# A change to a kernel

A Trainium2 kernel in raw Bass. Each change is traced through the code before it is run; then its result is given, and at the end why.

## The inputs

From the reference program:

~~~python
D_MODEL = 1024
BATCH = 1
SEQ = 512
DEPTH = 1
MEM_LEN = 256
CONV_W = 512
CONV_WIDTH = 3
ATT_HEADS = 8
ATT_DH = 64
ATT_W = ATT_HEADS * ATT_DH
MOBA_BLOCK = 256
MOBA_TOPK = 3
Q_CHUNK = 16
MEM_HEADS = 4
MEM_DH = 128
MEM_W = MEM_HEADS * MEM_DH
NUM_BUCKETS = 32
MAX_EXACT = NUM_BUCKETS // 2
MAX_DISTANCE = 1024
D_FF = 2816
FFN_CONV_WIDTH = 3
N_BRANCHES = 3
RMS_EPS = 1e-6
NEG = -1e30
IN_SPLITS = [CONV_W, CONV_W, CONV_W, ATT_W, ATT_W, ATT_W, MEM_W, D_MODEL, D_MODEL, D_MODEL]
IN_COLS = sum(IN_SPLITS)
IN_OFFSETS = list(np.cumsum(IN_SPLITS)[:-1])
HG_HEADS = 4
HG_DK = 128
HG_DV = 128
HG_WIDTH = HG_HEADS * HG_DV
SA_HEADS = 4
SA_DH = 64
SA_WIDTH = SA_HEADS * SA_DH
MEM_DH_2 = 64
MEM_WIDTH = MEM_HEADS * MEM_DH_2
MIX_WIDTH = HG_WIDTH + SA_WIDTH + MEM_WIDTH
IDX_HEADS = 8
IDX_DH = 64
TOPK_MAX = 256
N_MEM = 256
D_FF_2 = -(-8 * D_MODEL // (3 * 256)) * 256
CHUNK = 64
Q_BLOCK = 128
EPS = 1e-6
IN_WIDTH = sum(IN_SIZES)
f32 = jnp.float32
def setup_inputs(seed=0):
    out = dict(first_inputs(seed))
    for name, value in second_inputs(seed + 1).items():
        if name != "x":
            out[name + "_2"] = value
    return out
def setup_inputs(seed=0):
    import zlib
    import numpy as np
    out = dict(_drawn_inputs(seed))
    spreads = {}
    factors = {'g_mem': 7.573,
     'b_gate': 8.0,
     'ffn_conv_b': 5.857,
     'norm_mix_2': 6.531,
     'norm_mem_2': 41.967,
     'norm_ffn_2': 16.492,
     'hg_out_gain_2': 21.643,
     'sa_q_gain_2': 141.559,
     'sa_k_gain_2': 97.483,
     'mem_q_gain_2': 37.76,
     'mem_k_gain_2': 46.289}
    for name, (base, spread) in spreads.items():
        noise = np.random.default_rng([zlib.crc32(name.encode()), seed]).standard_normal(out[name].shape)
        drawn = base * np.exp(spread * noise) if base else spread * noise
        out[name] = __import__('jax').numpy.asarray(drawn.astype(out[name].dtype))
    for name, factor in factors.items():
        out[name] = (out[name] * factor).astype(out[name].dtype)
    return out
~~~

## The kernel

This version passes the check below. Parts that the changes do not touch are left out, as marked.

~~~python
import math
from contextlib import ExitStack
import numpy as np
import concourse.bass as bass
from concourse import mybir
F32 = mybir.dt.float32
F32R = mybir.dt.float32r
U8 = mybir.dt.uint8
ACT = mybir.ActivationFunctionType
ALU = mybir.AluOpType
AX = mybir.AxisListType
P = 128
D = 1024
KT = D // P
S = 512
# ... lines 16 to 69 left out
LOWS = [("mem", KT), ("x", KT), ("turn_mem", 4), ("turn_att", 4), ("conv", 4), ("merged", KT), ("ffn", KT),
        ("mem_2", KT), ("x_2", KT), ("turn_mix", KT), ("ffn_2", KT)]
# ... lines 72 to 76 left out
NORM_SUMS = {"mix": 8, "ffn": 16, "down": 32, "x_2": 40, "ffn_2": 52}
IW_SCALE = IDXH ** -0.5 * 64 ** -0.5
class Slot:
    def __init__(self, bank, before, ready, load, per=0, ready_per=0):
        self.bank, self.before, self.ready, self.load = bank, before, ready, load
        self.per, self.ready_per = per, ready_per
def plan_banks():
# ... lines 84 to 97 left out
    def loop(name, banks, times, ends, loads):
        own = [b for c, b in enumerate(banks) if c not in ends]
        for c, b in enumerate(banks):
            if c in ends:
                slot[name, c] = Slot(b, used[b] + banks[:c].count(b), ends[c] + 1, ends[c], banks.count(b), loads)
            else:
                earlier = [x for e, x in enumerate(banks[:c]) if e not in ends].count(b)
                slot[name, c] = Slot(b, used[b] + banks[:c].count(b), told[b] + earlier + 1, None, banks.count(b),
                                     own.count(b))
# ... lines 107 to 140 left out
    norm("ffn")
# ... lines 142 to 146 left out
    norm("x_2")
# ... lines 148 to 171 left out
    norm("ffn_2")
# ... lines 173 to 175 left out
class Chain:
    def __init__(self, engine, sem):
        self.engine, self.sem, self.n, self.add = engine, sem, 0, 0
    def __call__(self, ins):
        ins.then_inc(self.sem, 1)
        self.n += 1
        self.engine.wait_ge(self.sem, self.n + self.add)
    def enter(self, i, per):
        self.start, self.per, self.add = self.n, per, i * per
    def leave(self, times):
        assert self.n - self.start == self.per, (self.n - self.start, self.per)
        self.n += self.per * (times - 1)
        self.add = 0
def build(nc, A, out):
    slot = plan_banks()
    ctx = ExitStack()
    with ctx:
# ... lines 193 to 205 left out
        diag = at("diag", 102 * K, [TT, P])
# ... lines 207 to 209 left out
        ident = at("ident", small + 2816, [P])
        ones = at("ones", small + 3328, [P])
        st = at("st", small + 3840, [6, 16])
# ... lines 213 to 301 left out
        mem_tok_in, x_tok_in, tok_sums, mean_ready = (sem(x_) for x_ in ("mem_tok_in", "x_tok_in", "tok_sums",
                                                                         "mean_ready"))
        x_in, vec_in, const_in, onehot_in = (sem(x_) for x_ in ("x_in", "vec_in", "const_in", "onehot_in"))
        mem2_in, mask_in = sem("mem2_in"), sem("mask_in")
        set_up = sem("set_up")
        act_step, dve_step = sem("act_step"), sem("dve_step")
# ... lines 308 to 310 left out
        diag_ready = sem("diag_ready")
# ... lines 312 to 352 left out
        def _(sp):
# ... lines 354 to 389 left out
            sp.dma_start(ident[:, :], A["ident"]).then_inc(const_in, 16)
# ... lines 391 to 418 left out
        def _(pool):
# ... lines 420 to 435 left out
            pool.wait_ge(bank_free[slot["spread", "x_2"].bank], turn(("spread", "x_2")) + 1)
# ... lines 437 to 449 left out
        def _(act):
            link = Chain(act, act_step)
# ... lines 452 to 472 left out
            def root(width, sem_in, value):
                act.wait_ge(sem_in, value)
                nc.scalar.activation(st[:, 1, 0:width], st[:, 0, 0:width], ACT.Sqrt).then_inc(root_ready, 1)
            def norm_root(name, tokens):
                root(tokens // P, bank_free[7], turn(("sum", name)) + 1)
            def raised(hi, src, gain, j):
                nc.scalar.activation(hi, src, ACT.Copy, scale=vcol(gain, j)).then_inc(rounded, 1)
            def keep_rms(name, dst, tokens=S):
                ready(("spread", name))
                frees(("spread", name), nc.scalar.activation(dst[:, 0:tokens], B(("spread", name))[:, 0:tokens],
                                                             ACT.Copy))
            def tokens_out(name, dst, first=0, count=TT):
                for t in range(first, first + count):
                    ready((name, t))
                    frees((name, t), nc.scalar.activation(dst(t), B((name, t))[:, 0:COLS], ACT.Copy,
                                                          scale=st[:, 5, t % TT:t % TT + 1]))
# ... lines 489 to 492 left out
            def attention(kind, count, between=None):
                rb, tb = (row, pT) if kind in ("mem", "att") else (row_2, pT_2)
                for s in range(count + LAG):
# ... lines 496 to 504 left out
                    if s < count:
# ... lines 506 to 520 left out
            def head_root(width):
                n["heads"] += 1
                root(width, heads_ms, n["heads"])
# ... lines 524 to 526 left out
            nc.scalar.activation(st[:, 4, 15:16], ones[:, 0:1], ACT.Sqrt)
# ... lines 528 to 540 left out
            def token_squares(src, count, first):
                for t in range(count):
                    ins = nc.scalar.activation(src[:, t, :], src[:, t, :], ACT.Square,
                                               accum_out=st[:, 4, first + t:first + t + 1])
# ... lines 545 to 549 left out
            for j in range(KT):
                raised(h_hi[:, j, :], x[:, j, :], "g_pre_mix", j)
                if j == 1:
                    root(MT, mean_ready, 1)
# ... lines 554 to 561 left out
            for m in range(2):
                for t in (2 * m, 2 * m + 1):
                    ready(("mem_v", t))
                    frees(("mem_v", t), nc.scalar.activation(mv[:, t % 2, m * COLS:(m + 1) * COLS],
                                                             B(("mem_v", t))[:, 0:COLS], ACT.Copy,
                                                             scale=st[:, 5, 8 + t % 2:9 + t % 2]))
            root(TT, mean_ready, 2)
# ... lines 569 to 575 left out
            def value_tiles(s):
                if s % 2 == 0 and 2 <= s <= 16:
                    tokens_out("v", lambda t: v[:, t % 4, t // 4 * COLS:(t // 4 + 1) * COLS], first=s // 2 - 1, count=1)
# ... lines 579 to 586 left out
            def conv_loads(s):
                if s in CONV_STEPS:
                    round_w(FIRST["cc"] + 2 + CONV_STEPS.index(s))
# ... lines 590 to 623 left out
            norm_root("ffn", S)
            keep_rms("ffn", rms)
# ... lines 626 to 675 left out
            for t in range(4):
                ready(("mem_kv_2", t))
                dst = km_tok if t < 2 else vm
                frees(("mem_kv_2", t), nc.scalar.activation(dst[:, t % 2, :], B(("mem_kv_2", t))[:, 0:M], ACT.Copy,
                                                            scale=st[:, 5, 10 + t % 2:11 + t % 2]))
# ... lines 681 to 685 left out
            norm_root("x_2", S)
            keep_rms("x_2", rms)
# ... lines 688 to 692 left out
            for t in range(TT):
                ins = nc.scalar.activation(iw[:, t, :], B(("iw", 0))[:, t * IDXH:(t + 1) * IDXH], ACT.Copy,
                                           scale=st[:, 5, 4 + t:5 + t])
# ... lines 696 to 730 left out
            link(nc.scalar.activation(abs_z[:, :], abs_z[:, :], ACT.Exp, scale=-1.0))
# ... lines 732 to 741 left out
            for lv in range(LEVELS):
# ... lines 743 to 752 left out
                for t in range((LEVEL_PRODUCTS[lv - 1] if lv else 0) // KT, LEVEL_PRODUCTS[lv] // KT):
                    name, i = LEVEL_LOADS[t // 4], t % 4
                    dst = (tok[0], tok[1], tok[0], sv)[t // 4]
                    tokens_out(name, lambda t: dst[:, t, :], first=i, count=1)
# ... lines 757 to 767 left out
            for t in range(LEVEL_PRODUCTS[LEVELS - 1] // KT, 16):
                tokens_out("sv", lambda t: sv[:, t, :], first=t % 4, count=1)
# ... lines 770 to 775 left out
            def value_gate_tail(s):
                if s % 2 == 0 and 2 <= s <= 16:
                    if s == 2:
                        ready((("level", LEVELS - 1), 1))
                    tokens_out("hi", lambda t: v_hg[:, t % 4, t // 4 * COLS:(t // 4 + 1) * COLS], first=s // 2 - 1,
                               count=1)
                if s % 2 == 0 and 18 <= s <= 32:
# ... lines 783 to 786 left out
                    half_ = st[:, 5, 12 + t % TT:13 + t % TT]
                    nc.scalar.activation(g_tok[t // TT][:, t % TT, :],
                                         B(("hg", t))[:, 0:COLS], ACT.Copy, scale=half_)
                    if t >= 2:
                        act.wait_ge(gate_done, t - 1)
                    ins = nc.scalar.activation(th[t % 2][:, :], B(("hg", t))[:, 0:COLS], ACT.Tanh, scale=half_)
# ... lines 793 to 822 left out
            norm_root("ffn_2", S)
            keep_rms("ffn_2", rms)
# ... lines 825 to 841 left out
                up_2_turn("up_2", i)
            for m in range(2, 12):
                round_w(FIRST["down_2"] + m)
        @block.vector
        def _(dve):
            link = Chain(dve, dve_step)
            n = {"sum": 0, "root": 0, "low": 0, "heads": 0}
            def ready(key, i=None):
                dve.wait_ge(*completion(key, i))
            def frees(key, ins):
                ins.then_inc(bank_free[slot[key].bank], 1)
            def wait_free(key, i=None):
                dve.wait_ge(bank_free[slot[key].bank], turn(key, i) + 1)
            def split_w(m, i=None, per=0):
                if i is None and m >= NLOADS:
                    return
                dve.wait_ge(hi_ready, m + 1 if i is None else m + 1 + per * i)
                nc.vector.tensor_tensor(w_lo[m % 2][:, :], raw[m % 2][:, :], w_hi[m % 2][:, :].bitcast(F32),
                                        ALU.subtract).then_inc(lo_ready, 1)
            def split_part(m, part):
                if part == 0:
                    dve.wait_ge(hi_ready, m + 1)
                cut = slice(part * SLOT // 2, (part + 1) * SLOT // 2)
                ins = nc.vector.tensor_tensor(w_lo[m % 2][:, cut], raw[m % 2][:, cut],
                                              w_hi[m % 2][:, cut].bitcast(F32), ALU.subtract)
                if part == 1:
                    ins.then_inc(lo_ready, 1)
            def add_squares(first, tokens=S, into=None):
                into = ssq if into is None else into
                src = square[n["sum"] % 2][:, 0:tokens]
                dve.wait_ge(squared, n["sum"] + 1)
                if first:
                    nc.vector.tensor_copy(into[:, 0:tokens], src).then_inc(summed, 1)
                else:
                    dve.wait_ge(summed, n["sum"])
                    nc.vector.tensor_tensor(into[:, 0:tokens], into[:, 0:tokens], src, ALU.add).then_inc(summed, 1)
# ... lines 878 to 890 stand in the diff
                frees(("sum", name), nc.vector.tensor_scalar(st[:, 0, 0:width], B(("sum", name))[:, 0:width],
                                                             1.0 / D, EPS, ALU.mult, ALU.add))
                wait_free(("sum", name))
                inverse_root(width)
                if extra:
                    nc.vector.tensor_copy(st[:, 5, 10:12], st[:, 2, tokens // P:width]).then_inc(rms_col, 1)
                if keep is not None:
                    ins = nc.vector.tensor_copy(st[:, 5, keep:keep + tokens // P], st[:, 2, 0:tokens // P])
                    if name == "x_2":
# ... lines 900 to 908 stand in the diff
                nc.vector.tensor_tensor(lo, src, hi.bitcast(F32), ALU.subtract).then_inc(split, 1)
                if key is not None:
                    dve.wait_ge(split, n["low"])
                    dve.sem_inc(bank_free[slot[key].bank], 1)
            def low_gained(lo, src, gain, hi, j):
                n["low"] += 1
                dve.wait_ge(rounded, n["low"])
                nc.vector.scalar_tensor_tensor(out=lo, in0=src, scalar=vcol(gain, j), in1=hi.bitcast(F32),
                                               op0=ALU.mult, op1=ALU.subtract).then_inc(split, 1)
            def residual(name, src, gain, next_gain, tiles, between=None):
                spread = B(("spread", name))[:, :]
                ready(("spread", name))
                for j in tiles:
                    ins = nc.vector.scalar_tensor_tensor(out=src(j), in0=src(j), scalar=vcol(gain, j), in1=spread,
                                                         op0=ALU.mult, op1=ALU.mult)
                    if j == KT - 1:
                        frees(("spread", name), ins)
                        wait_free(("spread", name))
                    else:
                        link(ins)
                    nc.vector.tensor_tensor(x[:, j, :], x[:, j, :], src(j), ALU.add).then_inc(x_ready, 1)
                    if j > 1:
                        low_gained(h_lo[:, j - 1, :], x[:, j - 1, :], next_gain, h_hi[:, j - 1, :], j - 1)
                        add_squares(False)
                    if j == 0:
                        low_gained(h_lo[:, j, :], x[:, j, :], next_gain, h_hi[:, j, :], j)
                        add_squares(True)
                    if between is not None:
                        between(j)
                if j == KT - 1:
                    low_gained(h_lo[:, j, :], x[:, j, :], next_gain, h_hi[:, j, :], j)
                    add_squares(False)
            def times_rms(name, loads, dst, scale=None):
                for m in range(loads):
                    split_w(FIRST[name] + m + 1)
                    for t in (2 * m, 2 * m + 1):
                        ready((name, t))
# ... lines 946 to 954 left out
            def attention(kind, count, bias_of, dst, between=None):
                rb = row if kind in ("mem", "att") else row_2
                for s in range(count + LAG + 1):
                    if s < count:
                        w = UNIT0[kind] + s
                        _, h, i, keys = UNITS[w]
                        ready(("S", w))
                        S_ = B(("S", w))[:, 0:keys]
                        scale = 1.0
                        if UNITS[w][0] in ("mem", "mem_2"):
                            link(nc.vector.reduce_max(mx[:, w % 8, 0:1], S_, AX.X))
                            scale = MDH ** -0.5 if kind == "mem" else 1.0
                        else:
                            if w >= NLP:
                                ready(("T", w - NLP))
                            frees(("S", w), nc.vector.tensor_tensor_reduce(
                                out=rb[w % NLP][:, 0:keys], in0=S_, in1=bias_of(h, i), scale=1.0, scalar=-3e38,
                                op0=ALU.add, op1=ALU.max, accum_out=mx[:, w % 8, 0:1]))
                            wait_free(("S", w))
                        nc.vector.tensor_scalar(mx[:, w % 8, 1:2], mx[:, w % 8, 0:1], -scale, None, ALU.mult
                                                ).then_inc(neg_max, 1)
                    if s >= LAG + 1:
                        w = UNIT0[kind] + s - LAG - 1
                        _, h, i, keys = UNITS[w]
                        dve.wait_ge(exp_ready, w + 1)
                        link(nc.vector.reciprocal(mx[:, w % 8, 3:4], mx[:, w % 8, 2:3]))
                        ready(("O", w))
                        d = dst(h, i) if kind != "mem_2" else dst(h, i, UNITS[w][0])
                        frees(("O", w), nc.vector.tensor_scalar(d, B(("O", w))[:, 0:d.shape[-1]], mx[:, w % 8, 3:4],
                                                                None, ALU.mult))
                    if between is not None:
                        between(s)
            def turned(name, tiles, hi, lo):
                for j in tiles:
                    low_part(lo(j), B((name, j))[:, :], hi(j), (name, j))
            def token_norm(tokens, first, keep):
                count = tokens // P
                dve.wait_ge(tok_sums, 1 + keep_of.index(keep))
                nc.vector.tensor_scalar(st[:, 0, 0:count], st[:, 4, first:first + count], 1.0 / D, EPS, ALU.mult, ALU.add
# ... lines 994 to 1002 stand in the diff
                low_gained(mn_lo[:, j, :], memT[:, j, :], "g_mem", mn_hi[:, j, :], j)
                if j in (1, KT // 2):
                    part_ = int(j > 1)
                    cut = slice(part_ * SLOT // 2, (part_ + 1) * SLOT // 2)
                    dve.wait_ge(hi_ready if part_ else hi_half, 1)
                    nc.vector.tensor_tensor(w_lo[0][:, cut], raw[0][:, cut], w_hi[0][:, cut].bitcast(F32), ALU.subtract
                                            ).then_inc(lo_ready if part_ else lo_half, 1)
            split_w(1)
            dve.wait_ge(const_in, 16)
            token_norm(M, 8, 8)
            for j in range(KT):
                low_gained(h_lo[:, j, :], x[:, j, :], "g_pre_mix", h_hi[:, j, :], j)
                if j == 1:
                    split_w(2)
                if j == 5:
                    split_w(3)
                    dve.wait_ge(bank_free[6], turn(("spread", "mem")) + 1)
                    for t in (2, 3, 0, 1):
                        ready(("mem_k", t))
                        frees(("mem_k", t), nc.vector.tensor_tensor(mk[:, t, :], B(("mem_k", t))[:, 0:M], rms_mem[:, :],
                                                                    ALU.mult))
            split_w(4)
            token_norm(S, 10, 0)
            split_w(5)
            wait_free(("spread", "x"))
            for t in range(4):
                ready(("qm", t))
                normal("qm", t, qm[:, t, :])
                if t == 1:
                    split_w(6)
            split_w(FIRST["v"] + 1)
            attention("mem", MHEADS * TT, None, lambda h, i: o_tok[:, i, h * MDH:(h + 1) * MDH],
                      between=lambda s: s in (8, 9) and split_part(FIRST["q"], s - 8))
            turned("turn_mem", range(4), lambda j: br_hi[:, 8 + j, :], lambda j: br_lo[:, 8 + j, :])
            times_rms("q", 2, lambda t: q[:, t, :], DH ** -0.5)
            for m in range(2):
                split_w(FIRST["k"] + m + 1)
# ... lines 1040 to 1049 left out
            def conv_branch(s):
                for part_ in range(2):
                    if s - part_ in CONV_STEPS:
                        split_part(FIRST["cc"] + 2 + CONV_STEPS.index(s - part_), part_)
                if s - 1 in CONV_TILE[4:8]:
                    t = CONV_TILE.index(s - 1) - 4
                    link(nc.vector.tensor_scalar(cy[:, t, :], u[:, t % 2, :], vcol("conv_mix_w", 8 + t), None, ALU.mult))
                    for back in (1, 2):
                        link(nc.vector.scalar_tensor_tensor(
                            out=cy[:, t, back:], in0=u[:, t % 2, 0:S - back], scalar=vcol("conv_mix_w", 4 * (2 - back) + t),
                            in1=cy[:, t, back:], op0=ALU.mult, op1=ALU.add))
                if s not in CONV_TILE:
                    return
                part_, t = divmod(CONV_TILE.index(s), 4)
# ... lines 1064 to 1066 left out
                elif part_ == 1:
                    wait_free(("cc", t))
                    link(nc.vector.tensor_tensor(cc[:, t, :], cc[:, t, :], rms[:, :], ALU.mult))
# ... lines 1070 to 1072 left out
                else:
                    link(nc.vector.tensor_tensor(cy[:, t, :], cy[:, t, :], rms[:, :], ALU.mult))
                    ready(("cb", t))
                    frees(("cb", t), nc.vector.tensor_tensor(cy[:, t, :], B(("cb", t))[:, :], cy[:, t, :], ALU.mult))
            attention("att", HEADS * TT, toeplitz, lambda h, i: o_tok[:, i, h * DH:(h + 1) * DH], between=conv_branch)
            turned("turn_att", range(4), lambda j: br_hi[:, 4 + j, :], lambda j: br_lo[:, 4 + j, :])
            for t in range(4):
                low_part(br_lo[:, t, :], cy[:, t, :], br_hi[:, t, :])
            dve.wait_ge(split, n["low"])
            for t in range(4):
                nc.vector.memset(merged[:, 2 * t:2 * t + 2, :], 0.0).then_inc(merge_add, 1)
            with dve.Fori(0, 3) as i:
                link.enter(i, 8)
                for half in range(2):
                    for m in range(3):
                        split_w(FIRST["branch"] + 3 * half + m + 1, i, 6)
                        for t in range(2 * m, 2 * m + 2) if m < 2 else ():
                            dve.wait_ge(merge_add, 1 + 4 * half + t + 8 * i)
                            ready(("branch", 8 * half + t), i)
                            normal("branch", 8 * half + t, gate[:, t, :])
                    for t in range(4):
                        c = 8 * half + 4 + t
                        dve.wait_ge(gated, 4 * half + t + 1 + 8 * i)
                        ready(("branch", c), i)
                        link(nc.vector.tensor_tensor(part[t % 2][:, :], B(("branch", c))[:, :], gate[:, t, :],
                                                     ALU.mult))
                        dve.sem_inc(bank_free[4 + t], 1)
                        dve.wait_ge(merge_add, 4 + 4 * half + t + 8 * i)
                        nc.vector.tensor_tensor(merged[:, 4 * half + t, :], merged[:, 4 * half + t, :],
                                                part[t % 2][:, :], ALU.add).then_inc(merge_add, 1)
            link.leave(3)
            for j in range(KT):
                low_part(br_lo[:, j, :], merged[:, j, :], br_hi[:, j, :])
            for m in range(4):
                split_w(FIRST["w_out"] + m + 1)
                for j in (2 * m, 2 * m + 1):
                    add_squares(j == 0)
            norm_scale("mix", S)
# ... lines 1111 to 1118 stand in the diff
            def up_turn(name, i=None):
                it = 0 if i is None else i + 1
                for m in range(2):
                    if i is not None:
                        split_w(FIRST["up"] + m + 4, i, 2)
                    elif m:
                        split_w(FIRST["up"] + 3)
                    for c in (2 * m, 2 * m + 1):
                        ready((name, c), i)
                        normal(name, c, tap[c % 2][:, :])
                    for c in (2 * m, 2 * m + 1):
                        wait_free((name, c), i)
                        dve.wait_ge(seed, 4 * it + (c + 1))
                        col = VEC["ffn_conv_w"] + c % 2 + (FT if m else 0)
                        link(nc.vector.scalar_tensor_tensor(
                            out=y[c][:, 1:], in0=tap[c % 2][:, 0:S - 1],
                            scalar=vec[:, bass.ds(2 * it + (col + 2 * FT), 1)], in1=y[c][:, 1:], op0=ALU.mult,
                            op1=ALU.add))
                        nc.vector.scalar_tensor_tensor(
                            out=y[c][:, 2:], in0=tap[c % 2][:, 0:S - 2], scalar=vec[:, bass.ds(2 * it + col, 1)],
                            in1=y[c][:, 2:], op0=ALU.mult, op1=ALU.add).then_inc(conv_done, 1)
                    dve.wait_ge(conv_done, 4 * it + (2 * m + 2))
                for c in range(2):
                    dve.wait_ge(act_gate, 2 * it + (c + 1))
                    nc.vector.tensor_tensor(y[2 + c][:, :], y[2 + c][:, :], y[c][:, :], ALU.mult).then_inc(prod, 1)
                for c in range(2):
                    dve.wait_ge(a_up, 2 * it + (c + 1))
                    nc.vector.tensor_tensor(a_lo[:, bass.ds(1024 * it + 512 * c, 512)], y[2 + c][:, :],
                                            a_hi[:, bass.ds(1024 * it + 512 * c, 512)].bitcast(F32), ALU.subtract
                                            ).then_inc(a_down, 1)
            up_turn("up_first")
            with dve.Fori(0, FT // 2 - 1) as i:
                link.enter(i, 4)
                up_turn("up", i)
            link.leave(FT // 2 - 1)
            dve.wait_ge(a_down, FT + 2)
            for g in range(4):
                for m in range(3):
                    if 3 * g + m + 2 <= 12:
                        split_w(FIRST["down"] + 3 * g + m + 2)
                    if m:
                        j = 2 * g + m - 1
                        low_gained(mn2_lo[:, j, :], mem2T[:, j, :], "norm_mem_2", mn2_hi[:, j, :], j)
                        add_squares(j == 0, M, ssq_mem)
                for j in (2 * g, 2 * g + 1):
                    add_squares(j == 0)
            norm_scale("down", S, extra=M)
            split_w(FIRST["mem_kv_2"] + 1)
            dve.wait_ge(bank_free[3], turn(("down", 3), 1) + 1)
            def between(j):
                if j == 0:
                    split_w(FIRST["iq"])
                if j == 2:
                    split_w(FIRST["iq"] + 1)
            out_tile = lambda j: down[:, j * S:(j + 1) * S]
# ... lines 1174 to 1181 stand in the diff
                dve.wait_ge(heads_sq, n["heads"])
                heads = lambda a: a[:, :, :].rearrange("p t (h d) -> p (t h) d", d=64)
                link(nc.vector.tensor_reduce(st[:, 0, 0:width], heads(sq), AX.X, ALU.add))
                link(nc.vector.tensor_scalar(st[:, 0, 0:width], st[:, 0, 0:width], 1.0 / 64, EPS, ALU.mult, ALU.add))
                dve.sem_inc(heads_ms, 1)
                inverse_root(width)
                nc.vector.tensor_tensor(heads(src), heads(src), st[:, 2, 0:width].unsqueeze(2)
                                        .to_broadcast([P, width, 64]), ALU.mult).then_inc(heads_norm, 1)
            wait_free(("spread", "x_2"))
            for t in range(4):
                ready(("iq", t))
                normal("iq", t, iq[:, t, :])
            head_norm(km_tok, km_sq, M)
            link(nc.vector.memset(ik[0][64:P, :], 0.0))
            link(nc.vector.memset(ik[1][0:64, :], 0.0))
            ready(("ik", 0))
            link(nc.vector.tensor_tensor(ik[0][0:64, :], B(("ik", 0))[0:64, :], rms[0:64, :], ALU.mult))
            frees(("ik", 0), nc.vector.tensor_tensor(ik[1][64:P, :], B(("ik", 0))[64:P, :], rms[64:P, :], ALU.mult))
            link(nc.vector.tensor_scalar(vec[:, VEC["sa_q_gain"]:VEC["sa_q_gain"] + 2],
                                         vec[:, VEC["sa_q_gain"]:VEC["sa_q_gain"] + 2], 64 ** -0.5, None, ALU.mult))
            split_w(FIRST["hf"])
            dve.wait_ge(set_up, 4)
            wait_free(("iw", 0))
            for w, (i, h) in enumerate(IDX):
                keys = P * (i + 1)
                wait_free(("idx", w))
                if w:
                    dve.wait_ge(relu_used, w)
                nc.vector.scalar_tensor_tensor(out=sel[:, i, 0:keys], in0=relu[w % 2][:, 0:keys],
                                               scalar=iw[:, i, h:h + 1], in1=sel[:, i, 0:keys], op0=ALU.mult,
                                               op1=ALU.add).then_inc(relu_used, 1)
            dve.wait_ge(relu_used, len(IDX))
            for i in range(1, TT):
                link(nc.vector.tensor_tensor(sel[:, i, P * i:P * (i + 1)], sel[:, i, P * i:P * (i + 1)], causal[:, :],
                                             ALU.add))
            def top_keys(first, last):
                for r in range(first, last):
                    i, step = 1 + r // (TOPK // 8), r % (TOPK // 8)
                    scores = sel[:, i, 0:P * (i + 1)]
                    link(nc.vector.max(st[:, 4, 0:8], scores))
                    link(nc.vector.match_replace(scores, in_to_replace=st[:, 4, 0:8], in_values=scores,
                                                 imm_value=TAKEN))
                    if step == TOPK // 8 - 1:
                        link(nc.vector.tensor_scalar(scores, scores, TAKEN, NEG, ALU.not_equal, ALU.mult))
# ... lines 1226 to 1233 left out
            for m in range(2):
                if m == 0:
                    dve.wait_ge(log_in, 4)
                    dve.wait_ge(log_ready, 1)
                    link(nc.vector.scalar_tensor_tensor(out=sfx[:, :], in0=lf[:, :], scalar=0.0, in1=abs_z[:, :],
                                                        op0=ALU.max, op1=ALU.add))
# ... lines 1240 to 1250 left out
            nc.vector.tensor_scalar(st[:, 5, 12:16], st[:, 5, 0:4], 0.5, None, ALU.mult).then_inc(half_rms, 1)
            def keep(h, lv, key):
                ready(key)
                frees(key, nc.vector.copy_predicated(
                    aT[:, h, :].rearrange("p (c t) -> p c t", t=P),
                    masks[:, lv, :].unsqueeze(1).to_broadcast([P, TT, P]),
                    B(key)[:, :].rearrange("p (c t) -> p c t", t=P)))
            def keep_level(lv):
                l_ = 1 << lv
                for c in range(2):
# ... lines 1261 to 1264 left out
                    frees(key, nc.vector.copy_predicated(
                        aT[:, 2 * c:2 * c + 2, :].rearrange("p h t -> p (h t)")
                        .rearrange("p (c n two l) -> p c n two l", c=2 * TT, two=2, l=l_)[:, :, :, 1, :],
                        masks[:, lv, :].rearrange("p (n two l) -> p n two l", two=2, l=l_)[:, :, 1, :].unsqueeze(1)
                        .to_broadcast([P, 2 * TT, P // (2 * l_), l_]),
                        B(key)[:, :].rearrange("p (c n l) -> p c n l", c=2 * TT, l=l_)))
            for lv in range(LEVELS):
# ... lines 1272 to 1278 left out
                nc.vector.tensor_tensor(pairs(sfx)[:, :, 0, :], pairs(sfx)[:, :, 0, :],
                                        pairs(lf)[:, :, 1, half - 1:half].to_broadcast([P, blocks, half]),
                                        ALU.subtract).then_inc(suffix_ready, 1)
                dve.wait_ge(suffix_ready, lv + 1)
                nc.vector.tensor_tensor(pairs(lf)[:, :, 1, :], pairs(lf)[:, :, 1, :],
                                        pairs(lf)[:, :, 0, half - 1:half].to_broadcast([P, blocks, half]),
                                        ALU.add).then_inc(prefix_ready, 1)
                if lv == 0:
                    for h in range(HG):
                        keep(h, LEVELS, ("self", h))
# ... lines 1289 to 1300 left out
            link(nc.vector.tensor_tensor(qf[:, :], qf[:, :], z[1][:, :], ALU.mult))
            def value_gate_tail(s):
# ... lines 1303 to 1307 left out
                if TAIL + 3 <= s < TAIL + 6:
                    c = s - TAIL - 3
                    ready(("state", c))
                    if c == 0:
                        link(nc.vector.tensor_copy(state[:, 0, :, :], B(("state", 0))[:, :]
                                                   .rearrange("p (h d) -> p h d", d=HDK)))
                    else:
                        for h in range(HG):
                            ins = nc.vector.scalar_tensor_tensor(
                                out=state[:, c, h, :], in0=state[:, c - 1, h, :], scalar=e_last[:, h, c:c + 1],
                                in1=B(("state", c))[:, h * HDK:(h + 1) * HDK], op0=ALU.mult, op1=ALU.add)
                        link(ins)
                    dve.sem_inc(bank_free[slot["state", c].bank], 1)
                    dve.sem_inc(state_ready, 1)
                if TAIL + 6 <= s < TAIL + 10:
                    c = s - TAIL - 6
                    dve.wait_ge(squared, n["sum"] + 1)
                    nc.vector.tensor_reduce(st[:, 0, HG * c:HG * (c + 1)], hg_sq[c % 2][:, :]
                                            .rearrange("p (h d) -> p h d", d=HDK), AX.X, ALU.add).then_inc(summed, 1)
                    n["sum"] += 1
                if s == NORM_HG - 1:
                    dve.wait_ge(summed, n["sum"])
                    link(nc.vector.tensor_scalar(st[:, 0, :], st[:, 0, :], 1.0 / HDK, EPS, ALU.mult, ALU.add))
                    dve.sem_inc(heads_ms, 1)
                    n["heads"] += 1
                if s == NORM_HG:
                    inverse_root(HG * TT)
                if s % 2 == 0 and 18 <= s <= 32:
                    t = s // 2 - 9
                    wait_free(("hg", t))
                    g_ = g_tok[t // TT][:, t % TT, :]
                    nc.vector.scalar_tensor_tensor(out=g_, in0=th[t % 2][:, :], scalar=1.0, in1=g_, op0=ALU.add,
                                                   op1=ALU.mult).then_inc(gate_done, 1)
                if NORM_HG + 2 <= s < NORM_HG + 2 + TT:
                    c = s - NORM_HG - 2
                    dve.wait_ge(gate_done, TT + c + 1)
                    wait_free(("o_hg", c))
                    for h in range(HG):
                        o_ = mix[:, c, MIX_HG + h * HDK:MIX_HG + (h + 1) * HDK]
                        ins = nc.vector.scalar_tensor_tensor(
                            out=o_, in0=o_, scalar=st[:, 2, HG * c + h:HG * c + h + 1],
                            in1=g_tok[h // 2][:, c, h % 2 * HDK:(h % 2 + 1) * HDK], op0=ALU.mult, op1=ALU.mult)
                    ins.then_inc(hg_scaled, 1)
            attention("mem_2", 2 * SAH * TT, lambda h, i: sel[:, i, 0:P * (i + 1)] if i else causal[:, :],
                      lambda h, i, unit: mix[:, i, (MIX_MEM if unit == "mem_2" else MIX_SA) + h * 64:
                                             (MIX_MEM if unit == "mem_2" else MIX_SA) + (h + 1) * 64],
                      between=value_gate_tail)
            for j in range(KT):
                if 2 <= j < 6:
                    low_gained(mo_lo[:, j, :], B(("turn_mix", j))[:, :], "hg_out_gain", mo_hi[:, j, :], 0)
                    dve.wait_ge(split, n["low"])
                    dve.sem_inc(bank_free[slot["turn_mix", j].bank], 1)
                else:
                    turned("turn_mix", (j,), lambda j: mo_hi[:, j, :], lambda j: mo_lo[:, j, :])
            for m in range(4):
                split_w(FIRST["w_out_2"] + m + 1)
                for j in (2 * m, 2 * m + 1):
                    ready(("w_out_2", j))
                    frees(("w_out_2", j), nc.vector.tensor_tensor(x[:, j, :], B(("w_out_2", j))[:, :], x[:, j, :],
                                                                  ALU.add))
                for j in (2 * m, 2 * m + 1):
# ... lines 1369 to 1376 stand in the diff
                if i is not None:
                    split_w(FIRST["up_2"] + 4, i, 2)
                dve.wait_ge(prod, FT + 2 * it)
                for c in range(2):
                    ready((name, c), i)
                    normal(name, c, y[c][:, :])
                if i is not None:
                    split_w(FIRST["up_2"] + 5, i, 2)
                else:
                    split_w(FIRST["up_2"] + 3)
                dve.wait_ge(a_down, FT + 2 + 2 * it)
                for c in range(2):
                    ready((name, 2 + c), i)
                    normal(name, 2 + c, y[2 + c][:, :])
                for c in range(2):
                    wait_free((name, 2 + c), i)
                    dve.wait_ge(act_gate, FT + 2 * it + (c + 1))
                    nc.vector.tensor_tensor(y[2 + c][:, :], y[2 + c][:, :], y[c][:, :], ALU.mult).then_inc(prod, 1)
                for c in range(2):
                    dve.wait_ge(a_up, FT + 2 * it + (c + 1))
                    nc.vector.tensor_tensor(a_lo[:, bass.ds(1024 * it + 512 * c, 512)], y[2 + c][:, :],
                                            a_hi[:, bass.ds(1024 * it + 512 * c, 512)].bitcast(F32), ALU.subtract
                                            ).then_inc(a_down, 1)
            up_2_turn("up_2_first")
            with dve.Fori(0, FT // 2 - 1) as i:
                up_2_turn("up_2", i)
            for g in range(4):
                for m in range(3):
                    split_w(FIRST["down_2"] + 3 * g + m + 2)
                for j in (2 * g, 2 * g + 1):
                    ready(("down_2", j % 4), j // 4)
                    frees(("down_2", j % 4), nc.vector.tensor_tensor(x[:, j, :], B(("down_2", j % 4))[:, :],
                                                                     x[:, j, :], ALU.add))
        @block.tensor
        def _(pe):
            n = {"diag": 0, "heads": 0}
            def claim(key, i=None):
# ... lines 1414 to 1425 left out
            def feature_tile(o, m, c, ah, al, tokens=S, ktiles=KT, fresh=None, first=True, last=True, kk_=None):
                for kt in range(kk_ or ktiles):
# ... lines 1428 to 1430 left out
                    ins = product(o[:, 0:tokens], w(m, 1, ktiles)[:, kt, cs], w(m, 0, ktiles)[:, kt, cs], ah(kt),
# ... lines 1432 to 1450 left out
            def norm_sum(name, tokens, *sources):
                claim(("sum", name))
                pe.wait_ge(summed, NORM_SUMS[name])
                columns_ = [src[:, c * P:(c + 1) * P] for src, count in sources or ((ssq, tokens),)
                            for c in range(count // P)]
# ... lines 1456 to 1458 left out
            def norm_spread(name, tokens=S):
                n["diag"] += 1
                claim(("spread", name))
                pe.wait_ge(diag_ready, n["diag"])
                done(("spread", name), nc.tensor.matmul(B(("spread", name))[:, 0:tokens], ones[:, :],
                                                        diag[:, 0:tokens // P, :].rearrange("p c t -> p (c t)"),
# ... lines 1465 to 1487 left out
            def attention(kind, count, qk, vv, between=None):
                rb, tb = (row, pT) if kind in ("mem", "att") else (row_2, pT_2)
                for s in range(count + LAG + 1):
                    if LAG <= s < count + LAG and UNITS[UNIT0[kind] + s - LAG][0] in ("mem", "mem_2"):
                        u_ = UNIT0[kind] + s - LAG
                        pe.wait_ge(exp_ready, u_ + 1)
                        pe.sem_inc(bank_free[slot["S", u_].bank], 1)
                    if s < count:
# ... lines 1496 to 1499 left out
                        done(("S", u_), nc.tensor.matmul(B(("S", u_))[:, 0:keys], q_, k_, start=True, stop=True))
                    if LAG <= s < count + LAG:
# ... lines 1502 to 1505 left out
                        for c in range(keys // P):
                            ins = nc.tensor.transpose(B(("T", u_))[:, c * P:(c + 1) * P],
                                                      rb[u_ % NLP][:, c * P:(c + 1) * P], ident[:, :])
# ... lines 1509 to 1521 left out
            def turns(name, count, src, blocks):
                for j in range(count):
                    claim((name, j))
                    for t in range(blocks):
                        ins = nc.tensor.transpose(B((name, j))[:, t * P:(t + 1) * P], src(j, t), ident[:, :])
# ... lines 1527 to 1544 left out
            for c in range(2, 4):
                claim(("mem_k", c))
                done(("mem_k", c), feature_tile(B(("mem_k", c)), 1, c - 2, lambda kt: mn_hi[:, kt, :],
                                                lambda kt: mn_lo[:, kt, :], tokens=M))
# ... lines 1549 to 1586 left out
            def all_read(kind, count):
                for w_ in range(UNIT0[kind] + count - 2, UNIT0[kind] + count):
# ... lines 1589 to 1644 left out
            together("up_first", FIRST["up"], LOW_END["merged"], "ffn")
            norm_spread("ffn")
# ... lines 1647 to 1685 left out
            together("iq", FIRST["iq"], LOW_END["mem_2"], "x_2")
            norm_spread("x_2")
            def turn_heads(name, src, tokens):
                n["heads"] += 1
                pe.wait_ge(heads_norm, n["heads"])
                turns(name, 2, lambda f, t: src[:, t, f * P:(f + 1) * P], tokens // P)
# ... lines 1692 to 1702 left out
            for t in range(TT):
                ins = nc.tensor.transpose(B(("iw", 0))[:, t * IDXH:(t + 1) * IDXH],
                                          iwT[0:IDXH, t * P:(t + 1) * P], ident[0:IDXH, 0:IDXH])
# ... lines 1706 to 1722 left out
            def level_products(first, last):
                for p_ in range(first, last):
                    t, kt = divmod(p_, KT)
                    ld, key, ts = FIRST["sq"] + t // 4, (LEVEL_LOADS[t // 4], t % 4), slice(t % TT * P, (t % TT + 1) * P)
                    if p_ in TURNS or p_ - 3 in TURNS:
# ... lines 1728 to 1734 left out
                        for i in range(TT):
                            ins = nc.tensor.transpose(B((name, f))[:, i * P:(i + 1) * P], src[:, i, f * P:(f + 1) * P],
                                                      ident[:, :])
# ... lines 1738 to 1772 left out
            def tail(k):
                if 0 <= k < 3:
# ... lines 1775 to 1778 left out
                    for h in range(HG):
                        ins = nc.tensor.transpose(B(("turn_kd", c))[:, h * P:(h + 1) * P], chunk(kk, h, c), ident[:, :])
# ... lines 1781 to 1801 left out
            def mix_turn(j):
                claim(("turn_mix", j))
                for t in range(TT):
                    ins = nc.tensor.transpose(B(("turn_mix", j))[:, t * P:(t + 1) * P], mix[:, t, j * P:(j + 1) * P],
                                              ident[:, :])
# ... lines 1807 to 1836 left out
            feature_loads("w_out_2", 4, fresh=LOW_END["x_2"],
                          act=(lambda kt: mo_hi[:, kt, :], lambda kt: mo_lo[:, kt, :]))
            together("up_2_first", FIRST["up_2"], LOW_END["turn_mix"], "ffn_2")
            norm_spread("ffn_2")
# ... lines 1841 to 1894 left out
def kernel(**inputs):
# ... lines 1896 to 1898 left out
    arrays = {
# ... lines 1900 to 1907 left out
        "ident": np.eye(P, dtype=np.float32),
# ... lines 1909 to 1920 left out
~~~

## The check

Each version is built for the chip and then run in the instruction-level simulator with its race detector on. The run must end, and the outputs must be finite and agree with the reference within bounds. A version can fail by a data race, a semaphore race, a deadlock, NaN or inf, wrong values, a read of memory that it has not written, or a refusal by the build. The simulator fills memory that was never written with NaN and refuses most reads of bytes that still belong to an earlier tile.

## Change 1, to the kernel above

~~~diff
--- before.py
+++ after.py
@@ -878,13 +878,17 @@
                 n["sum"] += 1
             def inverse_root(width):
                 n["root"] += 1
-                ms, r, t = st[:, 0, 0:width], st[:, 2, 0:width], st[:, 3, 0:width]
+                ms, rr, r, half_ = (st[:, x_, 0:width] for x_ in range(4))
+                link(nc.vector.tensor_scalar(half_, ms, -0.5, None, ALU.mult))
                 dve.wait_ge(root_ready, n["root"])
                 link(nc.vector.reciprocal(r, st[:, 1, 0:width]))
-                link(nc.vector.tensor_tensor(t, r, r, ALU.mult))
-                link(nc.vector.tensor_tensor(t, t, ms, ALU.mult))
-                link(nc.vector.tensor_scalar(t, t, -0.5, 1.5, ALU.mult, ALU.add))
-                link(nc.vector.tensor_tensor(r, r, t, ALU.mult))
+                link(nc.vector.tensor_tensor(rr, r, r, ALU.mult))
+                link(nc.vector.tensor_tensor(rr, rr, half_, ALU.mult))
+                link(nc.vector.scalar_tensor_tensor(out=r, in0=rr, scalar=1.5, in1=r, op0=ALU.add, op1=ALU.mult))
+            def make_diag(count):
+                nc.vector.tensor_tensor(diag[:, 0:count, :], ident[:, :].unsqueeze(1).to_broadcast([P, count, P]),
+                                        st[:, 2, 0:count].unsqueeze(2).to_broadcast([P, count, P]), ALU.mult
+                                        ).then_inc(diag_ready, 1)
             def norm_scale(name, tokens, keep=None, extra=0):
                 width = (tokens + extra) // P
                 ready(("sum", name))
@@ -900,9 +904,7 @@
                         link(ins)
                         ins = nc.vector.tensor_scalar(st[:, 5, 4:8], st[:, 5, 0:4], IW_SCALE, None, ALU.mult)
                     ins.then_inc(rms_col, 1)
-                for c in range(tokens // P):
-                    ins = nc.vector.tensor_scalar(diag[:, c, :], ident[:, :], st[:, 2, c:c + 1], None, ALU.mult)
-                ins.then_inc(diag_ready, 1)
+                make_diag(tokens // P)
             def low_part(lo, src, hi, key=None):
                 n["low"] += 1
                 dve.wait_ge(rounded, n["low"])
@@ -994,9 +996,7 @@
                                         ).then_inc(mean_ready, 1)
                 inverse_root(count)
                 nc.vector.tensor_copy(st[:, 5, keep:keep + count], st[:, 2, 0:count]).then_inc(rms_col, 1)
-                for c in range(count):
-                    ins = nc.vector.tensor_scalar(diag[:, c, :], ident[:, :], st[:, 2, c:c + 1], None, ALU.mult)
-                ins.then_inc(diag_ready, 1)
+                make_diag(count)
             keep_of = (8, 0)
             dve.wait_ge(vec_in, 16)
             for j in range(KT):
@@ -1111,8 +1111,8 @@
             split_w(FIRST["up"] + 1)
             wait_free(("w_out", KT - 1))
             residual("mix", lambda j: mixed[:, j, :], "g_post_mix", "g_pre_ffn", range(KT))
+            norm_scale("ffn", S)
             split_w(FIRST["up"] + 2)
-            norm_scale("ffn", S)
             for c in range(2):
                 nc.vector.memset(y[2 + c][:, :], 0.0).then_inc(a_down, 1)
             wait_free(("spread", "ffn"))
@@ -1174,8 +1174,8 @@
             residual("down", out_tile, "g_post_ffn", "norm_mix_2", range(4), between)
             dve.wait_ge(w_used, FIRST["mem_kv_2"] + 2)
             residual("down", out_tile, "g_post_ffn", "norm_mix_2", range(4, KT))
+            norm_scale("x_2", S, keep=0)
             split_w(FIRST["idx"])
-            norm_scale("x_2", S, keep=0)
             def head_norm(src, sq, tokens):
                 width = tokens // P * SAH
                 n["heads"] += 1
@@ -1369,8 +1369,8 @@
                     low_gained(h_lo[:, j, :], x[:, j, :], "norm_ffn_2", h_hi[:, j, :], j)
                     add_squares(j == 0)
             split_w(FIRST["up_2"] + 1)
+            norm_scale("ffn_2", S)
             split_w(FIRST["up_2"] + 2)
-            norm_scale("ffn_2", S)
             wait_free(("spread", "ffn_2"))
             def up_2_turn(name, i=None):
                 it = 0 if i is None else i + 1
~~~

### Trace

1. Hunks in order.
 - Hunk 1, `inverse_root`: the rows of `st` are renamed. `rr` is row 1 (formerly only the Sqrt result), `r` row 2, and `half_` row 3. A new `tensor_scalar` writes `half_` from `ms` (row 0) ahead of `dve.wait_ge(root_ready, n["root"])`. The Newton step is refolded into a `scalar_tensor_tensor`. `make_diag` is added, one broadcast `tensor_tensor` into `diag` that increments `diag_ready`.
 - Hunk 2, `norm_scale`: the per-column `diag` loop becomes `make_diag(tokens // P)`.
 - Hunk 3, `token_norm`: the same replacement, `make_diag(count)`.
 - Hunks 4, 5 and 6: `norm_scale` for "ffn", "x_2" and "ffn_2" moves above one `split_w` each (`up`+2, `idx`, `up_2`+2).

2. Arithmetic of hunk 1. The old result was r·(1.5 − 0.5·ms·r²). The new code gives half_ = −0.5·ms, rr = r², rr = −0.5·ms·r², and then (rr + 1.5)·r through `op0=ALU.add, op1=ALU.mult`. The value is the same up to rounding. With ms = 4 and r = 0.5: rr = 0.25, then −0.5, then (1.0)·0.5 = 0.5. No wrong value arises here.

3. Row 1 as scratch. Is the Sqrt result overwritten before it is read, or does ScalarE write the next root over a live `rr`? The reciprocal reads `st[:, 1, 0:width]` under `link`, which waits for its completion before `rr` is written. Each later `rr` access is linked as well. ScalarE's next `root` waits for a count (`bank_free[7]`, `mean_ready` or `heads_ms`) that VectorE raises only after its next mean, later in its own stream than the last linked `inverse_root` instruction. That orders the write.

4. Early read of `ms`, call by call. The new first line is `link(nc.vector.tensor_scalar(half_, ms, -0.5, None, ALU.mult))`. The `link` waits after this instruction, for its own increment; nothing inside `inverse_root` waits before it. The question is whether each caller has already waited for the write of row 0.
 - `norm_scale`: `frees(("sum", name), nc.vector.tensor_scalar(st[:, 0, 0:width], ...))` is followed by `wait_free(("sum", name))` before `inverse_root(width)`. The write has completed.
 - `head_norm`: `link(nc.vector.tensor_scalar(st[:, 0, 0:width], ...))` precedes `dve.sem_inc(heads_ms, 1)`. Completed.
 - `value_gate_tail`: at `s == NORM_HG - 1` the write of `st[:, 0, :]` is linked, and `inverse_root(HG * TT)` comes one trip later. Completed.
 - `token_norm`: `dve.wait_ge(tok_sums, 1 + keep_of.index(keep))`, then `nc.vector.tensor_scalar(st[:, 0, 0:count], st[:, 4, ...], 1.0 / D, EPS, ...).then_inc(mean_ready, 1)`, then directly `inverse_root(count)`. VectorE does not wait on `mean_ready` between the two.

5. `token_norm` by hand. First call, `token_norm(M, 8, 8)`: count = 2, and `tok_sums` ≥ 1 is met. Instruction X writes `st[:, 0, 0:2]` and on completion raises `mean_ready` to 1. Instruction Y then reads `st[:, 0, 0:2]` and writes `st[:, 3, 0:2]`. Only after Y comes the `dve_step` wait, then `dve.wait_ge(root_ready, 1)`. Second call, `token_norm(S, 10, 0)`: count = 4, `mean_ready` goes to 2, with the same adjacency.

 In the old code, the first VectorE reader of row 0 after X came behind the `root_ready` wait. ScalarE raises that after `root(MT, mean_ready, 1)`, whose wait is met by X completing. The cross-engine round trip carried the order; the new read stands ahead of it.

6. Does queue order on VectorE close this? The Trainium skill's VectorE page says the drain between operations does not make a same-engine read after write safe: without a semaphore, a following operation was measured reading a just-written tail, or a [P,1] statistic, stale. X writes only two columns, so all of the output is tail. X and Y are adjacent, with neither a wait nor an intervening VectorE instruction. The kernel agrees in style: every other dependent pair traced here is separated by `link`, `wait_free` or a semaphore wait. The pair is therefore an unordered write and read of `st[:, 0, 0:2]`.

7. `half_` in row 3: the last reader of row 3 in an earlier call is the linked `tensor_tensor(rr, rr, half_)`. ScalarE touches rows 0, 1, 4 and 5 in the printed lines. No conflict follows.

8. `make_diag`. `ident[:, :].unsqueeze(1).to_broadcast([P, count, P])` and `st[:, 2, 0:count].unsqueeze(2).to_broadcast([P, count, P])` both keep dim 0 as 128 partitions, with zero-step later dims; `diag[:, 0:count, :]` matches in shape. Both inputs start at partition 0, so no quadrant mismatch arises. `r` was completed under `link`. `const_in` is waited before the first `token_norm`, so `ident` is loaded. There is still one increment of `diag_ready` per norm, on an instruction that now covers every column. The reuse of `diag` after the previous spread matmul stands where it did in the stream or behind the same `ready(("sum", ...))` waits.

9. Moved `norm_scale` calls. Could PE need the split of `up`+2 before giving `("sum", "ffn")`? The first up turn takes four tiles, two loads, `up` and `up`+1, and `split_w(FIRST["up"] + 1)` is still ahead of the residual. The body of `together` is left out, so the exact position of the sum is unseen. For "x_2", `iq` and `iq`+1 are split inside `between`, before the sum; for "ffn_2", `up_2`+1 is still split before it. No printed line forms a cycle.

10. Weighing. The values, the row reuse, the broadcast operands and the moves all hold on the printed lines. The exposed place is `token_norm`, where Y reads row 0 immediately after X writes it, with only a later wait. It occurs on every schedule at the first call, early in the kernel and ahead of any effect of the moved hunks. The forecast is a data race on `st[:, 0, 0:2]`, reported before any value could be compared.

Verdict before the run: it fails with a data race (chance of passing: 4 in 100).

### Result

The version failed with a data race.

~~~text
RaceCondition: Single-core race (core 0)
READ(st_68) without proper synchronization with prior op WRITE(st_68) which is DVE instruction #12, but this READ is only synchronized with DVE instructions through #0.
Prior Instruction I-2001 : DVE TensorScalarPtr wait:S[tok_sums]>=1 out=[dt.float32@st_68_set:[[96, 128], [1, 2]]] in=[dt.float32@st_68_set+72:[[96, 128], [1, 2]], 0.0009765625, 0.000001] op0=AluOpType.mult reverse0=False op1=AluOpType.add reverse1=False apply_transpose=False is_tensor_scalar_addr=False is_scalar_tensor_tensor=False is_tensor_tensor_scan=False negate_second_output=False  update:S[mean_ready]++1
Current Instruction I-2002 : DVE TensorScalarPtr out=[dt.float32@st_68_set+48:[[96, 128], [1, 2]]] in=[dt.float32@st_68_set:[[96, 128], [1, 2]], -0.5] op0=AluOpType.mult reverse0=False op1=AluOpType.bypass reverse1=False apply_transpose=False is_tensor_scalar_addr=False is_scalar_tensor_tensor=False is_tensor_tensor_scan=False negate_second_output=False  update:S[dve_step]++1
~~~

## Trying a fix

Steps 4 to 6 found this. I-2001 is the mean in `token_norm`, incrementing `mean_ready`; I-2002 is the new `half_` multiply, reading the same two `st` columns with no wait between. The repair tried here awaits that mean before `inverse_root(count)`; the other callers already do.

~~~diff
--- before.py
+++ after.py
@@ -995,4 +995,5 @@
                 nc.vector.tensor_scalar(st[:, 0, 0:count], st[:, 4, first:first + count], 1.0 / D, EPS, ALU.mult, ALU.add
                                         ).then_inc(mean_ready, 1)
+                dve.wait_ge(mean_ready, 1 + keep_of.index(keep))
                 inverse_root(count)
                 nc.vector.tensor_copy(st[:, 5, keep:keep + count], st[:, 2, 0:count]).then_inc(rms_col, 1)
~~~

The mean raises `mean_ready` on completion, to 1 for keep 8 and to 2 for keep 0, exactly what the new wait asks, so `half_` reads finished columns in both calls. The wait depends only on the instruction just issued and cannot block. The second increment follows the first wait in VectorE's own order, so no count is ambiguous. The remaining risk is the moved `norm_scale` calls, whose counterparts are partly left out. Chance of passing: 88 in 100.

The patched version passed the check.

The run confirms the forecast in the simulator; the patched version was not run on a chip. The wait cures the fault. It keeps every line of the change and gives up only the overlap of the mean with the `half_` multiply, which can still run beside ScalarE's Sqrt. Putting the multiply behind the `root_ready` wait would lose that too. For `keep` 0 the count 2 needs both means' increments; the first call already waited for the first, so only the mean just issued is outstanding. The moved `norm_scale` calls were not tested alone.

## Why change 1 failed

The rule comes from the message and the Trainium skill's VectorE page: the drain between consecutive dependent VectorE operations does not make a read after write safe, so a completion must be waited for. Before the change, ScalarE's round trip through `root_ready` supplied that wait in `token_norm`. A chip is exposed too; this exact pair on a chip is not run.

The trace in hindsight. The forecast was right. Steps 4 to 6 decided it: they checked every printed caller and singled out `token_norm`, and their account of the other three callers holds. The patched version keeps the row reuse, `make_diag` and the three moved `norm_scale` calls, so with the wait in place none of them fails this check. Step 9's ordering rested partly on the left-out body of `together`, as it says.

To carry over. When a read is moved or added ahead of a semaphore wait inside a shared helper, check in every caller that the producer's completion was already waited for, even when producer and reader are consecutive VectorE instructions.
